# A change to a kernel

A Trainium2 kernel in Tile. Each change is traced through the code before it is run; then its result is given, and at the end why.

## The inputs

From the reference program:

~~~python
D_MODEL = 1024
BATCH = 1
SEQ = 512
DEPTH = 2
HEAD_DIM = 64
BLOCK = 128
A_HEADS = 8
A_KV_HEADS = 2
WINDOW = 128
B_HEADS = 8
FOX_BIAS_INIT = 3.0
C_HEADS = 8
IDX_HEADS = 4
IDX_DIM = 64
DSA_TOPK_MAX = 256
D_HEADS = 8
MLA_Q_RANK = 256
MLA_KV_RANK = 128
MLA_NOPE = 64
MLA_ROPE = 32
MLA_V = 64
ROPE_THETA = 10000.0
N_EXPERTS = 16
N_GROUPS = 4
EXPERTS_PER_GROUP = N_EXPERTS // N_GROUPS
TOPK_GROUPS = 1
TOPK_EXPERTS = 2
D_FF_EXPERT = 512
LN_EPS = 1e-5
RMS_EPS = 1e-6
ALPHA = (2 * DEPTH) ** 0.25
BETA = (8 * DEPTH) ** -0.25
N_EVEN = (DEPTH + 1) // 2
N_ODD = DEPTH // 2
MIX_WIDTH = A_HEADS * HEAD_DIM + B_HEADS * HEAD_DIM
EVEN_SIZES = (A_HEADS * HEAD_DIM, A_KV_HEADS * HEAD_DIM, A_KV_HEADS * HEAD_DIM,
              B_HEADS * HEAD_DIM, B_HEADS * HEAD_DIM, B_HEADS * HEAD_DIM, B_HEADS)
EVEN_VALUE_SLOTS = (2, 5)
ODD_VALUE_SLOTS = (2,)
kernel_name = 'hybrid_swa_fox_dsa_mla_grouped_moe_deepnorm'
_drawn_inputs = setup_inputs
def setup_inputs(seed: int = 0) -> dict:
    key = jax.random.key(seed)
    ks = jax.random.split(key, 20)
    nrm = lambda k, shape, scale: jax.random.normal(k, shape, jnp.float32) * scale
    even_in, odd_in = sum(EVEN_SIZES), sum(ODD_SIZES)
    ukv_scale = jnp.tile(jnp.concatenate([jnp.ones((MLA_NOPE,), jnp.float32),
                                          jnp.full((MLA_V,), BETA, jnp.float32)]), D_HEADS)
    return {
        'x': nrm(ks[0], (BATCH, SEQ, D_MODEL), 1.0),
        'even_w_in': nrm(ks[1], (N_EVEN, D_MODEL, even_in), D_MODEL ** -0.5) * _col_scale(EVEN_SIZES, EVEN_VALUE_SLOTS),
        'even_b_f': FOX_BIAS_INIT + nrm(ks[2], (N_EVEN, B_HEADS), 0.1),
        'even_sinks': nrm(ks[3], (N_EVEN, A_HEADS), 1.0),
        'odd_w_in': nrm(ks[4], (N_ODD, D_MODEL, odd_in), D_MODEL ** -0.5) * _col_scale(ODD_SIZES, ODD_VALUE_SLOTS),
        'odd_q_norm': 1.0 + nrm(ks[5], (N_ODD, MLA_Q_RANK), 0.02),
        'odd_kv_norm': 1.0 + nrm(ks[6], (N_ODD, MLA_KV_RANK), 0.02),
        'odd_w_uq': nrm(ks[7], (N_ODD, MLA_Q_RANK, D_HEADS * (MLA_NOPE + MLA_ROPE)), MLA_Q_RANK ** -0.5),
        'odd_w_ukv': nrm(ks[8], (N_ODD, MLA_KV_RANK, D_HEADS * (MLA_NOPE + MLA_V)), MLA_KV_RANK ** -0.5) * ukv_scale,
        'w_o': nrm(ks[9], (DEPTH, MIX_WIDTH, D_MODEL), MIX_WIDTH ** -0.5 * BETA),
        'ln_g': 1.0 + nrm(ks[10], (DEPTH, 2, D_MODEL), 0.02),
        'ln_b': nrm(ks[11], (DEPTH, 2, D_MODEL), 0.02),
        'router_w': nrm(ks[12], (D_MODEL, N_EXPERTS), D_MODEL ** -0.5),
        'router_b': nrm(ks[13], (N_EXPERTS,), 0.01),
        'moe_w_gate': nrm(ks[14], (DEPTH, N_EXPERTS, D_MODEL, D_FF_EXPERT), D_MODEL ** -0.5),
        'moe_w_up': nrm(ks[15], (DEPTH, N_EXPERTS, D_MODEL, D_FF_EXPERT), D_MODEL ** -0.5 * BETA),
        'moe_w_down': nrm(ks[16], (DEPTH, N_EXPERTS, D_FF_EXPERT, D_MODEL), D_FF_EXPERT ** -0.5 * BETA),
    }
def setup_inputs(seed=0):
    import zlib
    import numpy as np
    out = dict(_drawn_inputs(seed))
    spreads = {}
    factors = {'even_b_f': 56.952,
     'even_sinks': 5.367,
     'odd_q_norm': 8.0,
     'odd_kv_norm': 8.0,
     'odd_w_uq': 2.9}
    for name, (base, spread) in spreads.items():
        noise = np.random.default_rng([zlib.crc32(name.encode()), seed]).standard_normal(out[name].shape)
        drawn = base * np.exp(spread * noise) if base else spread * noise
        out[name] = jnp.asarray(drawn.astype(out[name].dtype))
    for name, factor in factors.items():
        out[name] = (out[name] * factor).astype(out[name].dtype)
    return out
~~~

## The kernel

This version passes the check below. Parts that the changes do not touch are left out, as marked.

~~~python
from contextlib import ExitStack
import numpy as np
import concourse.bass as bass
import concourse.tile as tile
from concourse import mybir
from concourse._compat import with_exitstack
F32 = mybir.dt.float32
F32R = mybir.dt.float32r
F16 = mybir.dt.float16
BF16 = mybir.dt.bfloat16
I32 = mybir.dt.int32
U32 = mybir.dt.uint32
AF = mybir.ActivationFunctionType
ALU = mybir.AluOpType
AX = mybir.AxisListType
PSUM = bass.MemoryType.PSUM
DRAM = bass.MemoryType.DRAM
D = 1024
S = 512
NT = 4
KD = 8
HD = 64
NE = 16
FF = 512
ALPHA = 4.0 ** 0.25
# ... lines 26 to 29 left out
CAP = 96
# ... lines 31 to 41 left out
def trunk_kernel(ctx: ExitStack, tc, x_in, even_w_in, even_b_f, even_sinks, odd_w_in,
# ... lines 43 to 46 left out
    V, A, G, T = nc.vector, nc.scalar, nc.gpsimd, nc.tensor
# ... lines 48 to 51 left out
    const = ctx.enter_context(tc.tile_pool(name="const", bufs=1))
# ... lines 53 to 56 left out
    sm = ctx.enter_context(tc.tile_pool(name="sm", bufs=2))
# ... lines 58 to 63 left out
    def ps_a():
        return ps.tile([128, 512], F32, name="ps_a", tag="a", bufs=PSB[0])
    def ps_s():
        return ps.tile([128, 512], F32, name="ps_s", tag="s", bufs=PSB[1])
    def ps_o():
        return ps.tile([128, 512], F32, name="ps_o", tag="o", bufs=PSB[3])
    def ps_t():
        return ps.tile([128, 512], F32, name="ps_t", tag="t", bufs=PSB[2])
    jp = const.tile([128, 128], F32, name="jp")
    G.iota(jp, pattern=[[1, 128]], base=0, channel_multiplier=-1, allow_small_or_imprecise_dtypes=True)
    ident = const.tile([128, 128], F32, name="ident")
    V.tensor_scalar(ident, jp, 0.0, None, op0=ALU.is_equal)
    tri = const.tile([128, 128], F32, name="tri")
    V.tensor_scalar(tri, jp, 0.0, None, op0=ALU.is_ge)
    tri16 = const.tile([128, 128], F16, name="tri16")
    V.tensor_scalar(tri16, jp, 0.0, None, op0=ALU.is_gt)
# ... lines 80 to 88 left out
    V.tensor_scalar(trib, jp, 0.0, NEG, op0=ALU.is_gt, op1=ALU.mult)
    idb = const.tile([128, 128], BF16, name="idb")
    V.tensor_scalar(idb, jp, 0.0, None, op0=ALU.is_equal)
# ... lines 92 to 96 left out
    V.tensor_tensor(out=wbias, in0=wbias, in1=ndist[:, 256:512], op=ALU.add)
# ... lines 98 to 116 left out
    def wload(pieces, a, b):
        t = wp.tile([128, 2048], F32, name="wraw", tag="w")
        v = t[:, :a * b].rearrange("p (a b) -> p a b", a=a)
        for dst, src in pieces(v):
            nc.sync.dma_start(dst, src)
        return v
# ... lines 123 to 132 left out
    def ksplit(w, n, eng=V):
        rows = []
        for u in range(w.shape[1] // n):
            h, l = unit(w[:, u * n:(u + 1) * n, :], eng)
            rows += [(h[:, j, :], l[:, j, :]) for j in range(n)]
        return rows
    def mm3(o, lh, ll, rh, rl, first, last):
        T.matmul(o, lh, rh, start=first, stop=False)
        T.matmul(o, lh, rl, start=False, stop=False)
        T.matmul(o, ll, rh, start=False, stop=last)
    def split_to(hdst, ldst, src):
        A.copy(hdst, src)
        V.tensor_tensor(out=ldst, in0=src, in1=hdst.bitcast(F32), op=ALU.subtract)
    def rsqrt(var, eps, n):
        v = sm.tile([128, n], F32, name="rs_v", tag=f"rs_v{n}")
        V.tensor_scalar(v, var, eps, None, op0=ALU.add)
# ... lines 149 to 153 left out
        for _ in range(3):
# ... lines 155 to 171 left out
    def ln_stats(sts):
        n = len(sts)
        mv = sm.tile([128, n, 2], F32, name="mv", tag=f"mv{n}")
# ... lines 175 to 177 left out
    def ln_apply(y, mu, rs, gb, bb):
        V.scalar_tensor_tensor(out=y, in0=y, scalar=mu, in1=gb, op0=ALU.subtract, op1=ALU.mult)
        V.scalar_tensor_tensor(out=y, in0=y, scalar=rs, in1=bb, op0=ALU.mult, op1=ALU.add)
    def ln_apply_pool(y, mu, rs, gb, bb):
        G.tensor_scalar(y, y, mu, rs, op0=ALU.subtract, op1=ALU.mult)
        G.tensor_tensor(out=y, in0=y, in1=gb, op=ALU.mult)
        G.tensor_tensor(out=y, in0=y, in1=bb, op=ALU.add)
    xr = [const.tile([128, D], F32, name=f"xr{i}") for i in range(NT)]
    def transpose_x(i, XH, XL):
        for c in range(2):
            p = ps_t()
            for k in range(4):
                T.transpose(p[:, k * 128:(k + 1) * 128], xr[i][:, (c * 4 + k) * 128:(c * 4 + k + 1) * 128], ident)
            pv = p.rearrange("p (k t) -> p k t", k=4)
            split_to(XH.t[c][:, :, i * 128:(i + 1) * 128], XL.t[c][:, :, i * 128:(i + 1) * 128], pv)
    def proj_t(w, XH, XL):
        h, l = unit(w)
        o = ps_a()
        for k in range(KD):
            mm3(o, h[:, k, :], l[:, k, :], XH[k], XL[k], k == 0, k == KD - 1)
        return o
    def proj_n(rows, XH, XL, i, n):
        o = ps_a()
        for k in range(KD):
            mm3(o[:, :n], XH[k][:, i * 128:(i + 1) * 128], XL[k][:, i * 128:(i + 1) * 128],
                rows[k][0], rows[k][1], k == 0, k == KD - 1)
        return o
    HALF = (slice(0, 64), slice(64, 128))
    def stack_q(o, scales, dst):
        for h in range(2):
            a, b = HALF[h], HALF[1 - h]
            A.activation(out=dst[h][a], in_=o[a], func=AF.Copy, scale=scales[h])
            V.scalar_tensor_tensor(out=dst[h][b], in0=o[a], scalar=scales[h], in1=dst[h][a].bitcast(F32),
                                   op0=ALU.mult, op1=ALU.subtract)
    def stack_k(o, dup, low):
        for h in range(2):
            a, b = HALF[h], HALF[1 - h]
            A.copy(dup[h][a], o[a])
            G.tensor_copy(dup[h][b], dup[h][a])
            V.tensor_tensor(out=low[a], in0=o[a], in1=dup[h][a].bitcast(F32), op=ALU.subtract)
# ... lines 218 to 268 stand in the diff
    O = const.tile([128, NT, 2, NE], F16, name="O")
    M = const.tile([128, NT, NE], F16, name="M")
    gates = const.tile([128, NT, 2], F32, name="gates")
    idx = const.tile([128, NE], U32, name="idx")
    gslot = const.tile([128, NE], F32, name="gslot")
    def router_fold(l):
        gbT = const.tile([128, 2, KD], F32, name="gbT", tag="gbT")
        for j, src in enumerate((ln_g[l, 0], ln_b[l, 0])):
            nc.gpsimd.dma_start(gbT[:, j, :].unsqueeze(2), src.rearrange("(k p a) -> p k a", p=128, a=1))
# ... lines 278 to 280 left out
        p = ps_t()
        T.matmul(p[:, 0:2 * KD * NE], ones, rwgb.rearrange("p j k e -> p (j k e)"), start=True, stop=True)
        sc = const.tile([128, 2, NE], F32, name="rsc", tag="rsc")
        V.tensor_reduce(out=sc, in_=p[:, 0:2 * KD * NE].rearrange("p (j k e) -> p j e k", j=2, k=KD), axis=AX.X, op=ALU.add)
        rwg = rwgb[:, 0]
        V.scalar_tensor_tensor(out=rwg, in0=sc[:, 0:1, :].to_broadcast([128, KD, NE]), scalar=-1.0 / D, in1=rwg,
                               op0=ALU.mult, op1=ALU.add)
        return rwg, sc[:, 1, :]
    def choose(u):
        A.activation(out=aff.rearrange("p a b -> p (a b)"), in_=u, func=AF.Sigmoid)
        sel = sm.tile([128, NT, NE], F32, name="sel", bufs=1)
        V.tensor_tensor(out=sel, in0=aff, in1=rb.unsqueeze(1).to_broadcast([128, NT, NE]), op=ALU.add)
        sg = sel.rearrange("p t (g j) -> p (t g) j", j=4)
        pr = sm.tile([128, 16, 6], F32, name="pr", bufs=1)
        V.tensor_tensor(out=pr[:, :, 0:2], in0=sg[:, :, 0:2], in1=sg[:, :, 2:4], op=ALU.add)
        V.tensor_tensor(out=pr[:, :, 2:4], in0=sg[:, :, 0:4:2], in1=sg[:, :, 1:4:2], op=ALU.add)
        V.tensor_tensor(out=pr[:, :, 4:5], in0=sg[:, :, 0:1], in1=sg[:, :, 3:4], op=ALU.add)
        V.tensor_tensor(out=pr[:, :, 5:6], in0=sg[:, :, 1:2], in1=sg[:, :, 2:3], op=ALU.add)
        gs = sm.tile([128, NT, 4], F32, name="gs")
        V.tensor_reduce(out=gs.rearrange("p t g -> p (t g)"), in_=pr, axis=AX.X, op=ALU.max)
        gm = sm.tile([128, NT], F32, name="gm")
        V.tensor_reduce(out=gm, in_=pr.rearrange("p (t g) c -> p t (g c)", t=NT), axis=AX.X, op=ALU.max)
        V.tensor_tensor(out=gs, in0=gs, in1=gm.unsqueeze(2).to_broadcast([128, NT, 4]), op=ALU.is_equal)
        V.tensor_tensor(out=gs, in0=gs, in1=desc4.unsqueeze(1).to_broadcast([128, NT, 4]), op=ALU.mult)
        gm2 = sm.tile([128, NT], F32, name="gm2")
        V.tensor_reduce(out=gm2, in_=gs, axis=AX.X, op=ALU.max)
        V.tensor_tensor(out=gs, in0=gs, in1=gm2.unsqueeze(2).to_broadcast([128, NT, 4]), op=ALU.not_equal)
        V.scalar_tensor_tensor(out=sg, in0=gs.rearrange("p t g -> p (t g)").unsqueeze(2).to_broadcast([128, 16, 4]),
                               scalar=NEG, in1=sg, op0=ALU.mult, op1=ALU.add)
        m8 = sm.tile([128, NT, 8], F32, name="rm8", bufs=1)
        i8 = sm.tile([128, NT, 8], U32, name="ri8", bufs=1)
# ... lines 312 to 317 left out
        V.tensor_tensor(out=O.rearrange("p t c e -> p (t c) e"), in0=io16.unsqueeze(1).to_broadcast([128, 8, NE]),
                        in1=f8.rearrange("p t c -> p (t c)").unsqueeze(2).to_broadcast([128, 8, NE]), op=ALU.is_equal)
        V.tensor_tensor(out=M, in0=O[:, :, 0, :], in1=O[:, :, 1, :], op=ALU.add)
    def weights():
        t = sm.tile([128, NT, 2, NE], F32, name="gt", tag="gt", bufs=1)
        V.tensor_tensor(out=t, in0=O, in1=aff.unsqueeze(2).to_broadcast([128, NT, 2, NE]), op=ALU.mult)
        a2 = sm.tile([128, NT, 2], F32, name="a2")
        V.tensor_reduce(out=a2, in_=t, axis=AX.X, op=ALU.add)
        as_ = sm.tile([128, NT], F32, name="as_")
        V.tensor_tensor(out=as_, in0=a2[:, :, 0], in1=a2[:, :, 1], op=ALU.add)
        V.reciprocal(as_, as_)
        V.tensor_tensor(out=gates, in0=a2, in1=as_.unsqueeze(2).to_broadcast([128, NT, 2]), op=ALU.mult)
    def slots(work):
        pp = ps_t()
        Mf = M.rearrange("p t e -> p (t e)")
        T.matmul(pp[:, 0:NT * NE], tri16, Mf, start=True, stop=False)
        for j in range(1, NT):
            T.matmul(pp[:, j * NE:NT * NE], ones16, Mf[:, 0:(NT - j) * NE], start=False, stop=(j == NT - 1))
        sl = sm.tile([128, NT, NE], F32, name="sl", bufs=1)
        V.scalar_tensor_tensor(out=sl.rearrange("p t e -> p (t e)"), in0=pp[:, 0:NT * NE], scalar=1.0, in1=Mf,
                               op0=ALU.add, op1=ALU.mult)
        oh0 = work.tile([128, NT, CAP], F32, name="oh0")
        V.tensor_tensor(out=oh0, in0=slot1.unsqueeze(1).to_broadcast([128, NT, CAP]),
                        in1=sl[:, :, 0:1].to_broadcast([128, NT, CAP]), op=ALU.is_equal)
        return sl, oh0
    def after_slots(sl, oht, flag):
        Of = O.rearrange("p t c e -> p (t c) e")
        R = sm.tile([128, NT * 2, NE], F16, name="R", bufs=1)
        V.tensor_tensor(out=R, in0=Of, in1=recc.rearrange("p t c -> p (t c)").unsqueeze(2).to_broadcast([128, 8, NE]), op=ALU.mult)
        t = sm.tile([128, NT, 2, NE], F32, name="pt", tag="gt", bufs=1)
        V.tensor_tensor(out=t, in0=O, in1=sl.unsqueeze(2).to_broadcast([128, NT, 2, NE]), op=ALU.mult)
        pos = sm.tile([128, NT * 2], F32, name="pos")
        V.tensor_reduce(out=pos, in_=t.rearrange("p t c e -> p (t c) e"), axis=AX.X, op=ALU.add)
        sp = ps_s()
        for j in range(NT * 2):
            oh = sm.tile([128, CAP], F16, name="oh", bufs=4)
            V.tensor_scalar(oh, slot1, pos[:, j:j + 1], None, op0=ALU.is_equal)
            T.matmul(sp[:CAP, 0:NE], oh, R[:, j, :], start=(j == 0), stop=(j == NT * 2 - 1))
        V.tensor_scalar(idx[:CAP], sp[:CAP, 0:NE], OOB, None, op0=ALU.add)
        p = ps_t()
        for i in range(NT):
            eq = sm.tile([128, CAP], F32, name="eq")
            V.tensor_scalar(eq, slot1, sl[:, i, NE - 1:NE], None, op0=ALU.is_equal)
            T.transpose(p[:CAP, i * 128:(i + 1) * 128], eq, ident)
        A.copy(oht, p[:CAP, :])
        cnt = ps_t()
        for j in range(NT):
            T.matmul(cnt[:, 0:NE], ones16, M[:, j, :], start=(j == 0), stop=(j == NT - 1))
        V.tensor_reduce(out=flag, in_=cnt[:, 0:NE], axis=AX.X, op=ALU.max)
        weights()
        og = sm.tile([128, NT * 2, NE], F32, name="og", tag="gt", bufs=1)
        V.tensor_tensor(out=og, in0=O.rearrange("p t c e -> p (t c) e"),
                        in1=gates.rearrange("p t c -> p (t c)").unsqueeze(2).to_broadcast([128, 8, NE]), op=ALU.mult)
        sg = ps_t()
        for j in range(NT * 2):
            eq = sm.tile([128, CAP], F32, name="eq")
# ... lines 374 to 380 stand in the diff
        bcast(bb, ln_b[l, 0])
        sts = [sm.tile([128, 2, 6], F32, name="st", tag="st", bufs=6) for _ in range(NT)]
        if main:
            rwg, rsc = router_fold(l)
# ... lines 385 to 397 stand in the diff
                        T.transpose(p[:, k * 128:(k + 1) * 128], ys[:, k * 128:(k + 1) * 128], ident)
                    yT = work.tile([128, 512], F32, name="yT", tag="sg", bufs=2)
                    A.copy(yT, p)
                    for k in range(4):
                        T.matmul(lgs[:, c, i, :], yT[:, k * 128:(k + 1) * 128], rwg[:, c * 4 + k, :],
                                 start=(k == 0), stop=(k == 3))
                V.bn_stats(sts[i][:, c, :], ys)
                if c == 0:
                    continue
                mv, rs = ln_stats(sts[i:i + 1])
                mu = mv[:, 0, 0:1]
                if main:
                    V.scalar_tensor_tensor(out=u[:, i, :], in0=lgs[:, 0, i, :], scalar=rs, in1=rsc, op0=ALU.mult, op1=ALU.add)
                    V.scalar_tensor_tensor(out=u[:, i, :], in0=lgs[:, 1, i, :], scalar=rs, in1=u[:, i, :], op0=ALU.mult, op1=ALU.add)
                if i < NT - 1:
                    ln_apply(xr[i], mu, rs, gb, bb)
                    X1Q.dma_start(x1d[i * 128:(i + 1) * 128, :], xr[i])
        i = NT - 1
        for c, f in ((0, ln_apply_pool), (1, ln_apply)):
            cs = slice(c * 512, (c + 1) * 512)
            f(xr[i][:, cs], mu, rs, gb[:, cs], bb[:, cs])
        X1Q.dma_start(x1d[i * 128:(i + 1) * 128, :], xr[i])
        if main:
            choose(u.rearrange("p t e -> p (t e)"))
            return slots(work)
    def clear(yd, after):
        V.tensor_scalar(zero, after, 0.0, 0.0, op0=ALU.is_gt, op1=ALU.mult)
        yv = yd.rearrange("(p r) d -> p (r d)", p=128).rearrange("p (a b) -> p a b", b=256)
        for a in range(0, 16, 8):
            nc.gpsimd.dma_start(yv[:, a:a + 8, :], zero.unsqueeze(1).to_broadcast([128, 8, 256]))
    def even_mixer(yd):
        w = even_w_in[0].rearrange("(k p) c -> p k c", p=128)
        wo = w_o[0]
        with tc.tile_pool(name="ev", bufs=1) as ev, tc.tile_pool(name="evw", bufs=4) as work:
            XH = Rows("XH")
            XL = Rows("XL")
            sink = ev.tile([128, 8], F32, name="sink")
            bcast(sink, even_sinks[0])
            sinks = ev.tile([128, 8], F32, name="sinks")
            V.tensor_tensor(out=sinks, in0=sink, in1=islope, op=ALU.mult)
# ... lines 438 to 441 left out
            oR = ev.tile([128, 6, S], F32, name="oR")
            def q_tiles():
                return ev.tile([128, 4, S], F32R, name="qs", tag="qs", bufs=2)
            def k_tiles():
                t = ev.tile([128, 6, S], F32R, name="ks", tag="ks", bufs=2)
# ... lines 447 to 449 left out
            def q_a(g):
# ... lines 451 to 453 left out
                qs = q_tiles()
                for b in range(2):
                    h, l = unit(Wv[:, :, b, :, :])
                    o = ps_a()
                    for k in range(KD):
                        mm3(o, h[:, k, :], l[:, k, :], XH[k], XL[k], k == 0, k == KD - 1)
                    stack_q(o, [0.125 * 2.0 ** (2 * g + b + 4 * a + 1) for a in range(2)],
                            [qs[:, 2 * b + a, :] for a in range(2)])
                return qs
            def k_b(g):
                W = wload(cols(1280 + g * 256, 256), 8, 256)
# ... lines 465 to 469 left out
            def q_b(g):
                W = wload(cols(768 + g * 256, 256), 8, 256)
                qs = q_tiles()
                for b in range(2):
                    stack_q(proj_t(W[:, :, b * 128:(b + 1) * 128], XH, XL), [0.125] * 2,
                            [qs[:, 2 * b + a, :] for a in range(2)])
                return qs
            def values(n, trans=False):
                rows = []
                for kh in range(2):
                    ks = slice(kh * 4, kh * 4 + 4)
                    if n == 0:
                        W = wload(lambda v: [(v[:, :, 0:128], w[:, ks, 640:768]),
                                             (v[:, :, 128:324], w[:, ks, 1792:1988])], 4, 324)
                    else:
                        W = wload(lambda v: [(v, w[:, ks, 1988:2312])], 4, 324)
                    rows += ksplit(W, 2)
                for i in range(NT):
# ... lines 488 to 491 left out
                    o = proj_n(rows, XH, XL, i, 324)
                    if n == 0:
                        A.copy(vt[:, i, 0:324], o[:, 0:324])
                    else:
                        A.copy(vt[:, i, 324:640], o[:, 0:316])
                        V.tensor_tensor(out=z[:, i, :], in0=o[:, 316:324], in1=bf, op=ALU.add)
            def attn_a(b, qs):
                O = ps_o()
                for i in range(NT):
# ... lines 501 to 509 stand in the diff
                                 (sinks[:, b:b + 5:4], sink[:, b:b + 5:4]))
                    pv(work, pt, nb, O, i, lambda j, h: vt[:, i - nb + 1 + j, h * 64:h * 64 + 64])
                A.copy(oR[:, b, :], O)
            cc = ev.tile([128, NT, 8], F32, name="cc")
            cd = dram.tile([32, 128], F32, name="cd")
            def forget():
                az = ev.tile([128, 32], F32, name="az")
                zf = z.rearrange("p a b -> p (a b)")
                A.activation(out=az, in_=zf, func=AF.Abs)
                A.activation(out=az, in_=az, func=AF.Exp, scale=-1.0)
                A.activation(out=az, in_=az, func=AF.Ln, bias=1.0)
# ... lines 521 to 523 left out
                cp = ps_t()
                lff = lf.rearrange("p a b -> p (a b)")
                T.matmul(cp[:, 0:32], tri, lff, start=True, stop=False)
                for j in range(1, NT):
                    T.matmul(cp[:, j * 8:32], ones, lff[:, 0:32 - j * 8], start=False, stop=(j == NT - 1))
                A.copy(cc.rearrange("p a b -> p (a b)"), cp[:, 0:32])
                ct = ps_t()
                T.transpose(ct[0:32, 0:128], cc.rearrange("p a b -> p (a b)"), ident)
                cts = ev.tile([32, 128], F32, name="cts")
                V.tensor_scalar(cts, ct[0:32, 0:128], -1.0, None, op0=ALU.mult)
                nc.gpsimd.dma_start(cd, cts)
            def attn_b(b, qs, ks, dst):
                ncb = []
                for h in range(2):
                    t = work.tile([128, S], F32, name="ncb", tag="ncb", bufs=2)
                    src = cd.rearrange("(i h) t -> h i t", h=8)[2 * b + h]
                    nc.gpsimd.dma_start(t.rearrange("p (i t) -> p i t", i=4), src.partition_broadcast(128))
                    ncb.append(t)
                O = ps_o()
# ... lines 543 to 553 stand in the diff
                dst(O)
            x_load(0)
            values(0, True)
            ka = k_tiles()
            stack_k(proj_t(wload(cols(512, 128), 8, 128), XH, XL), [ka[0][:, a, :] for a in range(2)], ka[1][:, 0, :])
            q0 = q_a(0)
            attn_a(0, q0)
            q1 = q_a(1)
            attn_a(1, q0)
            values(1)
            clear(yd, oR[:, 0, 0:256])
            attn_a(2, q1)
            forget()
            attn_a(3, q1)
            ks, q0 = k_b(0), q_b(0)
            for b in range(2):
                attn_b(b, q0, ks, lambda O: A.copy(oR[:, 4 + b, :], O))
# ... lines 571 to 587 stand in the diff
        with tc.tile_pool(name="od", bufs=1) as od, tc.tile_pool(name="odw", bufs=4) as work:
            def big(nm, b, tg=None):
                return od.tile([128, b, S], F32, name=nm, tag=tg or nm)
            XH = Rows("XH")
            XL = Rows("XL")
            for i in range(NT):
                transpose_x(i, XH, XL)
            cst = od.tile([128, NT, 32], F32, name="cst")
            nc.gpsimd.dma_start(cst, rope_cs.rearrange("(t p) c -> p t c", p=128))
# ... lines 597 to 600 left out
            def rope(dst, x, i, nh, scl, tg):
# ... lines 602 to 604 left out
                t = [work.tile([128, nh, 16], F32, name=f"rp{tg}{j}", tag=f"rp{tg}{j}", bufs=1) for j in range(4)]
# ... lines 606 to 608 left out
                V.tensor_tensor(out=dst[:, :, 16:32], in0=t[2], in1=t[3], op=ALU.add)
            rows = []
            for kh in range(2):
                ks = slice(kh * 4, kh * 4 + 4)
                rows += ksplit(wload(lambda v: [(v[:, :, 0:64], w[:, ks, 576:640]),
                                                (v[:, :, 64:484], w[:, ks, 960:1380])], 4, 484), 2)
            vc = od.tile([128, NT, 64], F32, name="vc")
            wi = od.tile([128, NT, 4], F32, name="wi")
            krT = od.tile([128, S], F32, name="krT")
            latq = [hl.tile([128, 1024], F32R, name="latq", tag=t).rearrange("p (k t) -> p k t", k=2) for t in ("H", "L")]
            latk = [hl.tile([128, 1024], F32R, name="latk", tag=t)[:, 0:512] for t in ("H", "L")]
            for i in range(NT):
                o = proj_n(rows, XH, XL, i, 484)
                A.copy(vc[:, i, :], o[:, 0:64])
                A.activation(out=wi[:, i, :], in_=o[:, 64:68], func=AF.Copy, scale=0.5)
                sq = work.tile([128, S], F32, name="sq", tag="pT", bufs=3)
                ss = sm.tile([128, 2], F32, name="ss")
                A.activation(out=sq[:, 0:256], in_=o[:, 68:324], func=AF.Square, scale=256.0 ** -0.5, accum_out=ss[:, 0:1])
                A.activation(out=sq[:, 256:384], in_=o[:, 324:452], func=AF.Square, scale=128.0 ** -0.5, accum_out=ss[:, 1:2])
                rr = rsqrt(ss, RMS_EPS, 2)
                lat = work.tile([128, 512], F32, name="lat", tag="p")
# ... lines 630 to 640 left out
                ts_ = slice(i * 128, (i + 1) * 128)
# ... lines 642 to 644 left out
            kc = od.tile([128, S], F32, name="kc")
            ki = od.tile([128, S], F32, name="ki")
# ... lines 647 to 655 left out
            qi = big("qi", 2, "qi")
            for b in range(2):
                A.copy(qi[:, b, :], proj_t(W[:, :, b * 128:(b + 1) * 128], XH, XL))
            sc = 96.0 ** -0.5
            rows = ksplit(wload(lambda v: [(v, odd_w_uq[0].rearrange("(k p) c -> p k c", p=128))], 2, 768), 1)
            qnT = big("qnT", 4)
            qrT = big("qrT", 2)
            for i in range(NT):
                ts_ = slice(i * 128, (i + 1) * 128)
                qn = work.tile([128, 512], F32, name="qn", tag="p")
                qr = work.tile([128, 512], F32, name="qr", tag="pT", bufs=3)
                for c in range(2):
                    cs = slice(c * 384, (c + 1) * 384)
                    o = ps_a()
                    for k in range(2):
                        mm3(o[:, :384], latq[0][:, k, ts_], latq[1][:, k, ts_], rows[k][0][:, cs], rows[k][1][:, cs],
                            k == 0, k == 1)
                    ov = o[:, :384].rearrange("p (h d) -> p h d", h=4)
                    A.activation(out=qn[:, c * 256:(c + 1) * 256].rearrange("p (h d) -> p h d", h=4),
                                 in_=ov[:, :, 0:64], func=AF.Copy, scale=sc)
                    rope(qr[:, c * 128:128 + c * 128].rearrange("p (h d) -> p h d", h=4), ov[:, :, 64:96], i, 4, sc, "q")
                for c in range(2):
                    p = ps_t()
                    nb = 4 if c == 0 else 2
                    for j in range(nb):
                        T.transpose(p[:, j * 128:(j + 1) * 128], (qr if c else qn)[:, j * 128:(j + 1) * 128], ident)
                    A.copy((qrT if c else qnT)[:, :, ts_], p[:, :nb * 128].rearrange("p (k t) -> p k t", k=nb))
            W = wload(lambda v: [(v[:, 0, :], odd_w_ukv[0])], 1, 1024)
            Wv = W[:, 0, :].rearrange("p (h a c) -> p a h c", h=8, a=2)
            knT = big("knT", 4)
# ... lines 686 to 688 left out
            for b in range(4):
                o = ps_a()
                bs = slice(b * 128, (b + 1) * 128)
                mm3(o, uk[0][:, bs], uk[1][:, bs], latk[0], latk[1], True, True)
                A.copy(knT[:, b, :], o)
            for i in range(NT):
                o = ps_a()
                ts_ = slice(i * 128, (i + 1) * 128)
                mm3(o, latk[0][:, ts_], latk[1][:, ts_], uv[0], uv[1], True, True)
                A.copy(vd[:, i, :], o)
            score = {}
            for i in range(1, NT):
                n = (i + 1) * 128
# ... lines 702 to 714 stand in the diff
            def top_keys(i, rounds):
                for _ in range(rounds):
                    m8 = sm.tile([128, 8], F32, name="m8", tag=f"m8{i}")
                    V.max(m8, score[i])
                    V.match_replace(score[i], m8, score[i], TAKEN)
            def key_bias(i):
                V.tensor_scalar(score[i], score[i], TAKEN, NEG, op0=ALU.not_equal, op1=ALU.mult)
                n = (i + 1) * 128
                V.tensor_tensor(out=score[i], in0=score[i], in1=ndist[:, 512 - n:512], op=ALU.add)
            qc = [big(f"qc{g}", 2) for g in range(2)]
            def q_c(g):
                W = wload(lambda v: [(v, w[:, :, g * 256:(g + 1) * 256])], 8, 256)
                for b in range(2):
                    h, l = unit(W[:, :, b * 128:(b + 1) * 128])
                    o = ps_a()
                    for k in range(KD):
                        mm3(o, h[:, k, :], l[:, k, :], XH[k], XL[k], k == 0, k == KD - 1)
                    for a in range(2):
                        r = slice(a * 64, (a + 1) * 64)
                        A.activation(out=qc[g][r, b, :], in_=o[r, :], func=AF.Copy,
                                     scale=0.125 * 2.0 ** (4 * g + 2 * b + a + 1))
            def attn_d(b, dst):
                O = ps_o()
                for i in range(NT):
# ... lines 739 to 754 stand in the diff
                dst(O)
            def attn_c(b):
                O = ps_o()
# ... lines 758 to 767 stand in the diff
                split_to(oH[b], oL[b], O)
            oR = big("oR", 2, "qi")
            attn_d(0, lambda O: A.copy(oR[:, 0, :], O))
            q_c(0)
            if yd is not None:
                clear(yd, qc[0][:, 0, 0:256])
            attn_d(1, lambda O: A.copy(oR[:, 1, :], O))
# ... lines 775 to 780 stand in the diff
                split_to(oH[4 + b], oL[4 + b], oR[:, b, :])
            for rnd in range(16):
                for i in range(1, NT):
# ... lines 784 to 794 stand in the diff
        def wload2(pieces, a, b):
            n = (NE * 6 - 1 - nload[0]) % ring
            nload[0] += 1
            if n < 3:
                t = wp.tile([128, 2048], F32, name="wraw", tag="w")
            elif n < 3 + W2:
                t = mo.tile([128, 2048], F32, name="wraw2", tag="w2", bufs=W2)
            else:
# ... lines 803 to 811 left out
        sts = [sm.tile([128, 2, 6], F32, name="st", tag="st", bufs=6) for _ in range(NT)]
        def gather(e):
            G.indirect_dma_start(out=xg, out_offset=None, in_=x1d[:, :],
                                 in_offset=bass.IndirectOffsetOnAxis(ap=idx[:CAP, e:e + 1], axis=0),
                                 bounds_check=S - 1, oob_is_err=False)
        def rows_in():
            for c in range(2):
                p = ps_t()
                for k in range(4):
                    T.transpose(p[:, k * CAP:(k + 1) * CAP], xg[:, (c * 4 + k) * 128:(c * 4 + k + 1) * 128],
                                ident[:CAP, :CAP])
                put_rows(c, p)
        def put_rows(c, p):
            split_to(gH[:, c * 4:c * 4 + 4, :].rearrange("p k t -> p (k t)"),
                     gL[:, c * 4:c * 4 + 4, :].rearrange("p k t -> p (k t)"), p[:, 0:4 * CAP])
        def first_rows():
            for c in range(2):
                p = ps_t()
                for k in range(4):
                    for i in range(NT):
                        T.matmul(p[:, k * CAP:(k + 1) * CAP], xr[i][:, (c * 4 + k) * 128:(c * 4 + k + 1) * 128],
                                 oh0[:, i, :], start=(i == 0), stop=(i == NT - 1))
                put_rows(c, p)
        def up(e, wsrc):
            o = ps_s()
            wv = wsrc[l, e].rearrange("(k p) f -> p k f", p=128)
            for c in range(2):
                rows = ksplit(wload2(lambda v: [(v, wv[:, c * 4:c * 4 + 4, :])], 4, 512), 2,
# ... lines 840 to 857 left out
        def down(e, hH, hL):
            dv = moe_w_down[l, e].rearrange("(k p) d -> p k d", p=128)
            for c in range(2):
                cs = slice(c * 512, (c + 1) * 512)
                rows = ksplit(wload2(lambda v: [(v, dv[:, :, cs])], 4, 512), 2)
# ... lines 863 to 871 left out
        def spare(nm):
            return mo.tile([128, 2, D], F32, name=nm, tag="w2", bufs=W2)
# ... lines 874 to 918 left out
    def dense_moe(l, finish):
        with tc.tile_pool(name="de", bufs=1) as de:
# ... lines 921 to 946 left out
            with tc.For_i(0, NE, 1) as e:
# ... lines 948 to 951 left out
                es = bass.ds(e, 1)
                nc.sync.dma_start(wg, moe_w_gate[l, es].rearrange("a (k p) f -> p (a k) f", p=128))
                nc.sync.dma_start(wu, moe_w_up[l, es].rearrange("a (k p) f -> p (a k) f", p=128))
                nc.sync.dma_start(wd, moe_w_down[l, es].rearrange("a (k p) f -> p (a k) f", p=128))
                nc.sync.dma_start(ge.unsqueeze(2), gd[es].rearrange("a (t p) -> p t a", p=128))
                hT = de.tile([128, 4, S], F32, name="dhT")
                for m in range(4):
                    ms = slice(m * 128, (m + 1) * 128)
                    og, ou = ps_s(), ps_s()
                    for o, wt in ((og, wg), (ou, wu)):
                        for k in range(KD):
                            T.matmul(o, wt[:, k, ms], xt[k], start=(k == 0), stop=(k == KD - 1))
                    A.activation(out=hT[:, m, :], in_=og, func=AF.Silu)
                    V.tensor_tensor(out=hT[:, m, :], in0=hT[:, m, :], in1=ou, op=ALU.mult)
                for i in range(NT):
                    for c in range(2):
                        cs = slice(c * 512, (c + 1) * 512)
                        o = ps_a()
                        for m in range(4):
                            T.matmul(o, hT[:, m, i * 128:(i + 1) * 128], wd[:, m, cs], start=(m == 0), stop=(m == 3))
                        V.scalar_tensor_tensor(out=xr[i][:, cs], in0=o, scalar=ge[:, i:i + 1], in1=xr[i][:, cs],
                                               op0=ALU.mult, op1=ALU.add)
# ... lines 974 to 977 left out
            for i in range(NT):
                st = sm.tile([128, 2, 6], F32, name="st", tag="st", bufs=6)
                for c in range(2):
                    V.bn_stats(st[:, c, :], xr[i][:, c * 512:(c + 1) * 512])
                mv, rs = ln_stats([st])
                ln_apply(xr[i], mv[:, 0, 0:1], rs, gb, bb)
                finish(i)
    def write_out(i):
        nc.sync.dma_start(out[0, i * 128:(i + 1) * 128, :], xr[i])
    flags = const.tile([128, 2], F32, name="flags")
    def x_load(i):
        nc.sync.dma_start(xr[i], x_in[0, i * 128:(i + 1) * 128, :])
    x1d0 = dram.tile([S, D], F32, name="x1d0")
    x1d1 = dram.tile([S, D], F32, name="x1d1")
# ... lines 992 to 1000 stand in the diff
    layer(0, even_mixer, x1d0, yd0, lambda i: None)
    for i in range(NT):
        dump(f"x2_0_{i}", xr[i])
    layer(1, odd_mixer, x1d1, yd1, write_out)
    most = const.tile([128, 1], I32, name="most")
    V.tensor_reduce(out=flags[:, 0:1], in_=flags, axis=AX.X, op=ALU.max)
    V.tensor_copy(most, flags[:, 0:1])
    full = nc.values_load(most[0:1, 0:1], min_val=0, max_val=S)
    with tc.If(full > CAP):
        for i in range(NT):
            nc.sync.dma_start(xr[i], x1d0[i * 128:(i + 1) * 128, :])
        dense_moe(0, lambda i: None)
        out_proj(1, *odd_mixer(), x1d1, None, False)
# ... lines 1014 to 1017 left out
def kernel(**inputs):
# ... lines 1019 to 1024 left out
    for name, a in given.items():
        arrays[f"in_{name}_dram"] = a
        args.append(nc.dram_tensor(f"in_{name}_dram", a.shape, mybir.dt.from_np(a.dtype), kind="ExternalInput").ap())
    for i, (shape, dtype) in enumerate(_OUTS):
        dt = mybir.dt.from_np(np.dtype(dtype))
        args.append(nc.dram_tensor(f"out_{i}_dram", shape, dt, kind="ExternalOutput").ap())
# ... lines 1031 to 1035 left out
~~~

## The check

Each version is built for the chip and then run in the instruction-level simulator with its race detector on. The run must end, and the outputs must be finite and agree with the reference within bounds. A version can fail by a data race, a semaphore race, a deadlock, NaN or inf, wrong values, a read of memory that it has not written, or a refusal by the build. The simulator fills memory that was never written with NaN and refuses most reads of bytes that still belong to an earlier tile. Tile gives a tile its slot at its first write; tiles of one tag take their slots in the order in which the code first writes them, while other ready work may be reordered; a deadlock over slots is found when the kernel is built. The race detector takes semaphore waits and drains, with what follows from them, as order. Queue order serves between TensorE's matmuls and transposes, except in the row-tile case below; on another engine it does not order a compute instruction's write after an earlier compute instruction's read, whatever the distance. It also counts as data races, when nothing orders them, two engines on one PSUM bank and 32-partition quadrant, reads included; two matmuls from different row tiles of one tiling mode into one bank and quadrant; and two Pool instructions in which different Q7 cores both read or both write the same 16 partitions, the cores being counted from each operand's start partition. A wait on an engine's compute instruction covers its earlier compute instructions. Most reads of SBUF or PSUM bytes last written under another tensor's name are refused, padding included.

## Change 1, to the kernel above

~~~diff
--- before.py
+++ after.py
@@ -218,51 +218,55 @@
     def logits(Sp, h, q, dup, low, more=False):
         T.matmul(Sp, q, dup, start=True, stop=False)
         T.matmul(Sp, q[HALF[h]], low[HALF[h]], start=False, stop=not more)
-    def softmax(work, Sp, n, bias=None, slopes=None, sink=None, norm=None):
-        pt = [work.tile([128, 512], F32, name="p", tag="p") for _ in range(2)]
+    def pair(n, get):
+        if 2 * n <= 512:
+            t = get()
+            return [t[:, 0:n], t[:, n:2 * n]], [t[:, 0:2 * n]]
+        v = [get()[:, 0:n] for _ in range(2)]
+        return v, v
+    def softmax(work, Sp, n, bias=None, slopes=None, sink=None, norm=V):
+        pt, _ = pair(n, lambda: work.tile([128, 512], F32, name="p", tag="p"))
         mx = sm.tile([128, 2], F32, name="mx", bufs=4)
         sums = sm.tile([128, 2], F32, name="sums", bufs=4)
         for h in range(2):
             if bias:
-                V.tensor_tensor_reduce(out=pt[h][:, :n], in0=Sp[h][:, :n], in1=bias[h], scale=1.0,
+                V.tensor_tensor_reduce(out=pt[h], in0=Sp[h], in1=bias[h], scale=1.0,
                                        scalar=(sink[0][:, h:h + 1] if sink else TAKEN), op0=ALU.add, op1=ALU.max,
                                        accum_out=mx[:, h:h + 1])
             else:
-                V.tensor_reduce(out=mx[:, h:h + 1], in_=Sp[h][:, :n], axis=AX.X, op=ALU.max)
+                V.tensor_reduce(out=mx[:, h:h + 1], in_=Sp[h], axis=AX.X, op=ALU.max)
         nm = sm.tile([128, 2], F32, name="nm", bufs=4)
         if slopes:
             V.tensor_tensor(out=nm, in0=mx, in1=slopes[1], op=ALU.mult)
         else:
             V.tensor_scalar(nm, mx, -1.0, None, op0=ALU.mult)
+        if sink:
+            es = sm.tile([128, 2], F32, name="es", bufs=4)
+            V.tensor_tensor(out=es, in0=sink[1], in1=nm, op=ALU.add)
         for h in range(2):
-            A.activation(out=pt[h][:, :n], in_=(pt[h] if bias else Sp[h])[:, :n], func=AF.Exp,
+            A.activation(out=pt[h], in_=(pt if bias else Sp)[h], func=AF.Exp,
                          bias=nm[:, h:h + 1], scale=(slopes[0][h] if slopes else 1.0), accum_out=sums[:, h:h + 1])
         if sink:
-            es = sm.tile([128, 2], F32, name="es", bufs=4)
-            for h in range(2):
-                A.activation(out=es[:, h:h + 1], in_=sink[1][:, h:h + 1], func=AF.Exp, bias=nm[:, h:h + 1])
+            A.activation(out=es, in_=es, func=AF.Exp)
             V.tensor_tensor(out=sums, in0=sums, in1=es, op=ALU.add)
         ri = sm.tile([128, 2], F32, name="ri", bufs=4)
         V.reciprocal(ri, sums)
         for h in range(2):
-            if norm == "act":
-                A.activation(out=pt[h][:, :n], in_=pt[h][:, :n], func=AF.Copy, scale=ri[:, h:h + 1])
-            else:
-                V.tensor_scalar(pt[h][:, :n], pt[h][:, :n], ri[:, h:h + 1], None, op0=ALU.mult)
+            norm.tensor_scalar(pt[h], pt[h], ri[:, h:h + 1], 1.0, op0=ALU.mult, op1=ALU.mult)
         return pt
     def pv(work, pt, nb, O, i, vcols):
-        pTs = []
+        n = nb * 128
+        tp, tpa = pair(n, ps_t)
         for h in range(2):
-            tp = ps_t()
             for j in range(nb):
-                T.transpose(tp[:, j * 128:(j + 1) * 128], pt[h][:, j * 128:(j + 1) * 128], ident)
-            pT = work.tile([128, 512], F32, name="pT", tag="pT", bufs=3)
-            A.copy(pT[:, :nb * 128], tp[:, :nb * 128])
-            pTs.append(pT)
+                T.transpose(tp[h][:, j * 128:(j + 1) * 128], pt[h][:, j * 128:(j + 1) * 128], ident)
+        pT, pTa = pair(n, lambda: work.tile([128, 512], F32, name="pT", tag="pT", bufs=3))
+        for d_, s_ in zip(pTa, tpa):
+            A.copy(d_, s_)
         for j in range(nb):
             for h in range(2):
                 T.matmul(O[h * 64:(h + 1) * 64, i * 128:(i + 1) * 128], vcols(j, h),
-                         pTs[h][:, j * 128:(j + 1) * 128], start=(j == 0), stop=(j == nb - 1))
+                         pT[h][:, j * 128:(j + 1) * 128], start=(j == 0), stop=(j == nb - 1))
     def causal(S_, nb):
         T.matmul(S_[:, (nb - 1) * 128:nb * 128], idb, trib, start=False, stop=True)
     aff = const.tile([128, NT, NE], F32, name="aff")
@@ -374,7 +378,20 @@
             V.tensor_scalar(eq, slot1, pos[:, j:j + 1], None, op0=ALU.is_equal)
             T.matmul(sg[:CAP, 0:NE], eq, og[:, j, :], start=(j == 0), stop=(j == NT * 2 - 1))
         A.copy(gslot[:CAP], sg[:CAP, 0:NE])
-    def out_proj(l, chunk_src, oH, oL, x1d, work, main):
+    def half_proj(chunk, oH, oL, g, i):
+        o = ps_a()
+        for k in range(4):
+            ts_ = slice(i * 128, (i + 1) * 128)
+            mm3(o, oH[4 * g + k][:, ts_], oL[4 * g + k][:, ts_], *chunk[k], k == 0, k == 3)
+        return o
+    def out_proj0(chunk_src, oH, oL, g):
+        for c in range(2):
+            rows = ksplit(wload(chunk_src(c, g), 4, 512), 2)
+            for i in range(NT):
+                ys = xr[i][:, c * 512:(c + 1) * 512]
+                V.scalar_tensor_tensor(out=ys, in0=ys, scalar=ALPHA, in1=half_proj(rows, oH, oL, g, i),
+                                       op0=ALU.mult, op1=ALU.add)
+    def out_proj(l, chunk_src, oH, oL, g, x1d, work, main):
         lnt = wp.tile([128, 2, D], F32, name="lnt", tag="w")
         gb, bb = lnt[:, 0, :], lnt[:, 1, :]
         bcast(gb, ln_g[l, 0])
@@ -385,13 +402,10 @@
             u = sm.tile([128, NT, NE], F32, name="u", bufs=1)
             lgs = ps_s()[:, 0:2 * NT * NE].rearrange("p (c t e) -> p c t e", c=2, t=NT)
         for c in range(2):
-            rows = []
-            for g in range(2):
-                rows += ksplit(wload(chunk_src(c, g), 4, 512), 2)
+            rows = ksplit(wload(chunk_src(c, g), 4, 512), 2)
             for i in range(NT):
-                o = proj_n(rows, oH, oL, i, 512)
                 ys = xr[i][:, c * 512:(c + 1) * 512]
-                V.scalar_tensor_tensor(out=ys, in0=ys, scalar=ALPHA, in1=o, op0=ALU.mult, op1=ALU.add)
+                V.tensor_tensor(out=ys, in0=ys, in1=half_proj(rows, oH, oL, g, i), op=ALU.add)
                 if main:
                     p = ps_t()
                     for k in range(4):
@@ -501,9 +515,9 @@
                     nb = 2 if i else 1
                     n = nb * 128
                     k0 = (i + 1) * 128 - n
-                    Sp = [ps_s() for _ in range(2)]
+                    Sp, _ = pair(n, ps_s)
                     for h in range(2):
-                        logits(Sp[h][:, :n], h, qs[:, 2 * (b % 2) + h, i * 128:(i + 1) * 128], ka[0][:, h, k0:k0 + n],
+                        logits(Sp[h], h, qs[:, 2 * (b % 2) + h, i * 128:(i + 1) * 128], ka[0][:, h, k0:k0 + n],
                                ka[1][:, 0, k0:k0 + n])
                     pt = softmax(work, Sp, n, [wbias[:, 256 - n:256]] * 2,
                                  ([2.0 ** -(b + 1), 2.0 ** -(b + 5)], nslope[:, b:b + 5:4]),
@@ -543,11 +557,10 @@
                 for i in range(NT):
                     nb = i + 1
                     n = nb * 128
-                    Sp = [ps_s() for _ in range(2)]
+                    Sp, _ = pair(n, ps_s)
                     for h in range(2):
-                        logits(Sp[h][:, :n], h, qs[:, 2 * (b % 2) + h, i * 128:(i + 1) * 128],
+                        logits(Sp[h], h, qs[:, 2 * (b % 2) + h, i * 128:(i + 1) * 128],
                                ks[0][:, 2 * (b % 2) + h, :n], ks[1][:, b % 2, :n], True)
-                    for h in range(2):
                         causal(Sp[h], nb)
                     pt = softmax(work, Sp, n, [t[:, :n] for t in ncb])
                     pv(work, pt, nb, O, i, lambda j, h: vt[:, j, 128 + (2 * b + h) * 64:128 + (2 * b + h) * 64 + 64])
@@ -571,17 +584,20 @@
             ks, q1 = k_b(1), q_b(1)
             oH = Rows("XH")
             oL = Rows("XL")
-            for b in range(2, 4):
-                attn_b(b, q1, ks, lambda O: split_to(oH[4 + b], oL[4 + b], O))
-            for b in range(6):
-                split_to(oH[b], oL[b], oR[:, b, :])
             def wo_src(c, g):
                 cs = slice(c * 512, c * 512 + 512)
                 if g == 0:
                     return lambda v: [(v[0:64], wo[0:256, cs].rearrange("(k p) c -> p k c", p=64)),
                                       (v[64:128], wo[256:512, cs].rearrange("(k p) c -> p k c", p=64))]
                 return lambda v: [(v, wo[512:1024, cs].rearrange("(k p) c -> p k c", p=128))]
-            return wo_src, oH, oL
+            for b in range(4):
+                split_to(oH[b], oL[b], oR[:, b, :])
+            attn_b(2, q1, ks, lambda O: split_to(oH[6], oL[6], O))
+            out_proj0(wo_src, oH, oL, 0)
+            attn_b(3, q1, ks, lambda O: split_to(oH[7], oL[7], O))
+            for b in range(4, 6):
+                split_to(oH[b], oL[b], oR[:, b, :])
+            return wo_src, oH, oL, 1
     def odd_mixer(yd=None):
         w = odd_w_in[0].rearrange("(k p) c -> p k c", p=128)
         wo = w_o[1]
@@ -702,13 +718,13 @@
                 s_ = od.tile([128, n], F32, name=f"sc{i}")
                 score[i] = s_
                 for b in range(2):
-                    Sp = [ps_s() for _ in range(2)]
+                    Sp, _ = pair(n, ps_s)
                     for h in range(2):
                         r = slice(h * 64, h * 64 + 64)
-                        T.matmul(Sp[h][:, :n], qi[r, b, i * 128:(i + 1) * 128], ki[r, :n], start=True, stop=True)
+                        T.matmul(Sp[h], qi[r, b, i * 128:(i + 1) * 128], ki[r, :n], start=True, stop=True)
                     for h in range(2):
                         rl = work.tile([128, S], F32, name="rl", tag="p")
-                        A.activation(out=rl[:, :n], in_=Sp[h][:, :n], func=AF.Relu, scale=0.125)
+                        A.activation(out=rl[:, :n], in_=Sp[h], func=AF.Relu, scale=0.125)
                         V.scalar_tensor_tensor(out=s_, in0=rl[:, :n], scalar=wi[:, i, 2 * b + h:2 * b + h + 1],
                                                in1=(cm[:, 512 - n:512] if 2 * b + h == 0 else s_),
                                                op0=ALU.mult, op1=ALU.add)
@@ -739,16 +755,14 @@
                     nb = i + 1
                     n = nb * 128
                     qs = slice(i * 128, (i + 1) * 128)
-                    Sp = [ps_s() for _ in range(2)]
+                    Sp, _ = pair(n, ps_s)
                     for h in range(2):
-                        r = slice(h * 64, h * 64 + 64)
-                        T.matmul(Sp[h][:, :n], qnT[r, b, qs], knT[r, b, :n], start=True, stop=False)
-                    for h in range(2):
+                        r = HALF[h]
+                        T.matmul(Sp[h], qnT[r, b, qs], knT[r, b, :n], start=True, stop=False)
                         r0 = ((2 * b + h) % 4) * 32
                         r = slice(r0, r0 + 32)
-                        T.matmul(Sp[h][:, :n], qrT[r, b // 2, qs], krT[r, :n], start=False, stop=False,
+                        T.matmul(Sp[h], qrT[r, b // 2, qs], krT[r, :n], start=False, stop=False,
                                  tile_position=(r0, 0))
-                    for h in range(2):
                         causal(Sp[h], nb)
                     pt = softmax(work, Sp, n)
                     pv(work, pt, nb, O, i, lambda j, h: vd[:, j, (2 * b + h) * 64:(2 * b + h) * 64 + 64])
@@ -758,10 +772,10 @@
                 for i in range(NT):
                     nb = i + 1
                     n = nb * 128
-                    Sp = [ps_s() for _ in range(2)]
+                    Sp, _ = pair(n, ps_s)
                     for h in range(2):
                         r = slice(h * 64, h * 64 + 64)
-                        T.matmul(Sp[h][:, :n], qc[b // 2][r, b % 2, i * 128:(i + 1) * 128], kc[r, :n], start=True, stop=True)
+                        T.matmul(Sp[h], qc[b // 2][r, b % 2, i * 128:(i + 1) * 128], kc[r, :n], start=True, stop=True)
                     pt = softmax(work, Sp, n, [score[i] if i else wbias[:, 128:256]] * 2,
                                  ([2.0 ** -(2 * b + 1), 2.0 ** -(2 * b + 2)], nslope[:, 2 * b:2 * b + 2]))
                     pv(work, pt, nb, O, i, lambda j, h: vc[:, j, :])
@@ -775,6 +789,8 @@
             q_c(1)
             oH = Rows("XH")
             oL = Rows("XL")
+            def wo_src(c, g):
+                return lambda v: [(v, wo[g * 512:(g + 1) * 512, c * 512:(c + 1) * 512].rearrange("(k p) c -> p k c", p=128))]
             for b in range(2, 4):
                 attn_d(b, lambda O: split_to(oH[4 + b], oL[4 + b], O))
             for b in range(2):
@@ -784,11 +800,12 @@
                     top_keys(i, 1)
             for i in range(1, NT):
                 key_bias(i)
-            for b in range(4):
+            for b in range(2):
                 attn_c(b)
-            def wo_src(c, g):
-                return lambda v: [(v, wo[g * 512:(g + 1) * 512, c * 512:(c + 1) * 512].rearrange("(k p) c -> p k c", p=128))]
-            return wo_src, oH, oL
+            out_proj0(wo_src, oH, oL, 1)
+            for b in range(2, 4):
+                attn_c(b)
+            return wo_src, oH, oL, 0
     def moe(l, mo, sl, oh0, x1d, yd, flag, finish):
         nload = [0]
         ring = 5 + W2
@@ -992,9 +1009,9 @@
     yd0 = dram.tile([S, D], F32, name="yd0")
     yd1 = dram.tile([S, D], F32, name="yd1")
     def layer(l, mixer, x1d, yd, finish):
-        wo_src, oH, oL = mixer(yd)
+        proj = mixer(yd)
         with tc.tile_pool(name="mo", bufs=1) as mo:
-            sl, oh0 = out_proj(l, wo_src, oH, oL, x1d, mo, True)
+            sl, oh0 = out_proj(l, *proj, x1d, mo, True)
             for i in range(NT):
                 dump(f"x1_{l}_{i}", xr[i])
             moe(l, mo, sl, oh0, x1d, yd, flags[:, l:l + 1], finish)
~~~

### Trace

1. Hunks in order.
- New `pair(n, get)`: for `2 * n <= 512` both heads get columns `0:n` and `n:2n` of one tile; otherwise two tiles. `softmax` takes `pt` from it (tag `p`), forms `es` before the exponentials, and normalises with `norm.tensor_scalar`. `pv` takes `tp` (PSUM tag `t`) and `pT` (tag `pT`) from `pair`.
- New `half_proj` and `out_proj0`: K half `g` of the output projection, tag `a`, writing `xr[i]`. `out_proj` gains `g`.
- `out_proj` body: one `wload`, plain add into `ys`.
- `attn_a`: `Sp` from `pair(n, ps_s)`.
- `attn_b`: the same, with `causal` moved into the head loop.
- `even_mixer` tail: `split_to` of rows 0..3 first, `out_proj0(..., 0)` between `attn_b(2)` and `attn_b(3)`, returns `g = 1`.
- Indexer score loop: `Sp` from `pair`.
- `attn_d`: `Sp` from `pair`, three head loops merged into one.
- `attn_c`: `Sp` from `pair`.
- `odd_mixer`: `wo_src` moved up, `out_proj0(..., 1)` between `attn_c(1)` and `attn_c(2)`, returns `g = 0`.
- `layer`: unpacks `*proj`.

2. What `pair` gives in PSUM. `ps_s()` is `[128, 512]` fp32, 2048 bytes per partition, one bank. n = 128 gives head 0 bytes 0..511 and head 1 bytes 512..1023 of one bank; n = 256 gives bytes 0..1023 and 1024..2047 of one bank; n = 384 and 512 give two tiles, so two banks. Trips i = 0 and i = 1 of the causal loops share a bank, and every trip of `attn_a` does, since `nb = 2 if i else 1`.

3. Written-bits. Does head 1's `start=True` spoil head 0's sum? The Trainium skill, page "PSUM — Partial Sum Buffer", states that a first matmul clears the bits of the whole bank on the quadrants written, and leaves the data. In `attn_a`, `logits(Sp[0])` issues start, then stop; only then does `logits(Sp[1])` start. In `attn_b` the order is now logits(0), `causal(Sp[0])`, logits(1), `causal(Sp[1])`. In `attn_d` it is nope, rope, causal for head 0, then head 1. In the score loop and `attn_c` each matmul has `start=True, stop=True`. In issue order no group is open when the next one clears bits, so this hazard closes on the merged loops.

4. Score loop, by hand. i = 1, n = 256, b = 0:
`T.matmul(Sp[h], qi[r, b, ...], ki[r, :n], start=True, stop=True)` with `r = slice(h * 64, h * 64 + 64)`.
h = 0: operands on partitions 0..63, K = 64, row tile at 0; output 128 partitions, columns 0..255.
h = 1: operands on partitions 64..127, K = 64, row tile at 64; output 128 partitions, columns 256..511 of the same tile.
The Trainium skill, page "TensorE: Matmul & The Clock Gate", says the row of the tile position follows the operands' start partition and that matmuls in distinct row groups run concurrently. These two are consecutive on TensorE, have one tiling mode (64 rows by 128 columns) and write all four quadrants of one bank. Is anything between them? The first loop over h holds only the matmul; the `Relu` reads stand in the second loop, after both. The columns are disjoint, so there is no data dependency between the two writes, and Tile gives two TensorE instructions queue order only. The check excludes queue order across row tiles. Before the change `[ps_s() for _ in range(2)]` gave each row tile its own live tile, hence its own bank; that separation is gone. The pair is a bank conflict by the check's own rule, on b = 0 and again on b = 1. For i = 2 (n = 384) and i = 3 (n = 512) two tiles are used and the conflict does not arise.

5. `attn_c` repeats the shape: `qc[...][r, ...]` and `kc[r, :n]`, K = 64 at partitions 0 and 64, back to back. i = 0 writes columns 0..127 and 128..255 of one bank; i = 1 writes 0..255 and 256..511. The same conflict stands on two trips for each of four b.

6. Could layer 0 meet it earlier? `attn_a` issues per trip: K = 128 (`q`, `dup`), K = 64 at row 0 (`q[HALF[0]]`), K = 128, K = 64 at row 64. The two K = 64 matmuls are different row tiles of one mode in one bank. A full-array matmul stands between them, in other columns than head 0's. Whether the detector carries order through that matmul, the Trainium skill does not say. If it does not, the race is reported in `attn_a(0, q0)` at i = 0; if it does, step 4 is the first. `attn_d` has the like case: K = 64 at rows 0 and 64, K = 32 at rows r0 and r0 + 32, with the K = 128 `causal` between heads. The class of failure is the same either way.

7. Two engines on one shared bank. `softmax` with bias reads `Sp[h]` on VectorE only. Without bias (`attn_d`) VectorE reduces both heads, `nm` depends on both, and ScalarE's `Exp` depends on `nm`. In `pv` one `A.copy(d_, s_)` reads `tpa` over `0:2n` after all transposes, every column written. Tile serialises same-bank pairs of different engines within a tensor, which also covers TensorE against these readers. The transposes use `pt` on 128 partitions, a single row tile.

8. `softmax` values. `es = sink[1] + nm`, then `Exp`, equals the former `Exp` with `bias=nm`. `es` is written by VectorE before ScalarE reads it in place. `tensor_scalar(pt, pt, ri, 1.0, mult, mult)` is the earlier product times one, on SBUF, with `norm=V` at every printed call.

9. Projection split. Layer 0: `out_proj0(g=0)` reads `oH[0..3]`, written by the four `split_to` just before `attn_b(2)`; `xr` becomes `ALPHA * x + half 0`. `out_proj(g=1)` reads rows 4..7, written by `attn_b(2)`, `attn_b(3)` and the last loop. Layer 1: `out_proj0(g=1)` reads rows 4..7, written after `attn_d`; `out_proj(g=0)` reads rows 0..3 from `attn_c`. `ALPHA` is applied once in each layer's output projection, and `xr` was transposed into `XH`, `XL` earlier. The fallback call `out_proj(1, *odd_mixer(), x1d1, None, False)` now unpacks four values and matches seven parameters.

10. Slots. `out_proj0` takes tag `w` and the `H`, `L` slots of `unit` while `oH`, `oL` are live, as `out_proj` did with twice as many rows. In layer 0 `oH[0..3]` are first written before `attn_b(2)`, after `k_b(1), q_b(1)` have issued the last reads of `XH`. In layer 1, `latq` and `latk` are last read before the scores. `Rows`, `unit`, the `hl` pool and `PSB` are left out, so slot counts cannot be formed. No new tag appears, and `pair` asks for no more tiles than before.

11. Weighing. Values, written-bits and first writes close in steps 3, 8 and 9. A slot cycle at build is not shown by any printed line. The row-tile writes of steps 4 and 5 go into one bank and quadrant with nothing between them in the code, and `attn_a` may show the same conflict sooner. The run is expected to stop on a data race, a PSUM bank conflict between two row tiles, at the latest at the score loop's i = 1, b = 0.

Verdict before the run: it fails with a data race (chance of passing: 6 in 100).

### Result

The version failed with a data race.

~~~text
PsumBankConflict: PSUM bank conflict (core 0): PE WRITE(ps_s_462) and the earlier PE WRITE(ps_s_462) both use PSUM bank 5, partitions 0-31, and nothing orders them: the earlier instruction is PE instruction #202 and engine PE is only synchronized with PE instructions through #176. PSUM collision: two Tensor Engine matmuls from different row tiles (stationary operands at SBUF partitions 0 and 64, tiling mode 64x128) write the same PSUM bank quadrant (partitions 0-127 and 0-127) without ordering. The PE array runs different row tiles of one tiling mode concurrently; on trn2 this is NRT error 1004 (PSUM_COLLISION) at 4 or more fp32 columns per matmul and silently wrong sums at 1-2 columns.
Prior Instruction I-464 :  PE Matmult out=[dt.float32@ps_s_462_set:[[512, 128], [1, 128]]] in=[dt.float32r@ks_353_set+2048:[[3072, 64], [1, 128]], dt.float32r@qs_394_set:[[2048, 64], [1, 128]]] start_tensor_calc=False stop_tensor_calc=True tile_size=(64, 128) tile_position=(0, 0) 
Current Instruction I-466 :  PE Matmult out=[dt.float32@ps_s_462_set+128:[[512, 128], [1, 128]]] in=[dt.float32r@ks_353_set+198656:[[3072, 64], [1, 128]], dt.float32r@qs_394_set+131584:[[2048, 64], [1, 128]]] start_tensor_calc=False stop_tensor_calc=True tile_size=(64, 128) tile_position=(64, 0)  update:S[PE_49]+=4
~~~

## Trying a fix

Step 6 names this pair: #202 (I-464) is head 0's `low` matmul at row 0, I-466 is head 1's at row 64, both in `ps_s_462`. For the detector, the full-array matmul between them orders nothing. All five `pair(n, ps_s)` calls share the slip, steps 4 and 5 included; each head needs its own bank.

~~~diff
--- before.py
+++ after.py
@@ -220,5 +220,5 @@
         T.matmul(Sp, q[HALF[h]], low[HALF[h]], start=False, stop=not more)
     def pair(n, get):
-        if 2 * n <= 512:
+        if 2 * n <= 512 and get is not ps_s:
             t = get()
             return [t[:, 0:n], t[:, n:2 * n]], [t[:, 0:2 * n]]
~~~

Every score pair now takes two `s` tiles, as the kernel did before the change, so matmuls at rows 0 and 64 reach different banks. Packing stays for `p`, `pT` and the `t` transposes, which use all 128 partitions. The demand on tag `s` returns to its earlier count. The remaining risk is a later fault in the split projection, which the early stop could have hidden. Chance of passing: 88 in 100.

The patched version passed the check.

The run confirms that separate `ps_s` tiles remove the conflict and that nothing later fails this check; the patched version was not run on a chip. The patch cures the fault. It gives up the one-tile packing of scores when `2 * n <= 512`, at all five calls, and keeps it for `p`, `pT` and the transposes. The message tested only the `attn_a` call; the need at the other four rests on the code.

## Why change 1 failed

The deciding rule comes from the message and the check: two matmuls from different row tiles of one tiling mode may not write one PSUM bank and quadrant unordered, and queue order does not count across row tiles. The Trainium skill, page "PSUM — Partial Sum Buffer", agrees. Disjoint columns do not help. Before the change `Sp = [ps_s() for _ in range(2)]` gave each head its own live tile, hence its own bank.

A chip raises error 1004 when such writes overlap: likely for the adjacent pairs, unsettled for this separated pair.

The trace in hindsight. The cause was reached. Step 4 set out the rule and step 6 named the pair actually reported. One count in step 9 was false: with `g` added, `out_proj` takes eight parameters, not seven; the fallback call passes eight arguments, so it still matches.

The result settles step 6's doubt: the K = 128 matmul between the two does not order them for the detector. Step 6 lists `attn_d` as the like case; `attn_b` is another, with K = 64 at rows 0 and 64. The run stopped before the score loop, so the conflicts of steps 4 and 5 were not reached, and the patched version removes both. Step 10 rested on left-out lines; the patched version keeps `out_proj0` and the new order and passes, so no slot cycle arises from them.

To carry over. When a change packs two matmul outputs into one PSUM tile, check the start partition and K of each matmul's operands. Writes from two row tiles of one tiling mode into one bank and quadrant need an explicit order between them, even with disjoint columns and another matmul issued between them. Where their outputs cover the same quadrants, as here, separate banks remove the need.
